# A change to a kernel

A Trainium2 kernel in Tile. Each change is traced through the code before it is run; then its result is given, and at the end why.

## The inputs

From the reference program:

~~~python
D_MODEL = 1024
BATCH = 1
SEQ = 256
DEPTH = 1
CTX_LEN = 256
GRID_W = 64
POOL_WINDOWS = (2, 4, 8, 16)
POOL_GROUPS = len(POOL_WINDOWS)
POOL_GROUP_DIM = 128
POOL_WIDTH = POOL_GROUPS * POOL_GROUP_DIM
GLA_HEADS = 4
GLA_DK = D_MODEL // 2
GLA_DV = D_MODEL
GLA_HK = GLA_DK // GLA_HEADS
GLA_HV = GLA_DV // GLA_HEADS
GLA_GATE_RANK = 16
GLA_GATE_NORMALIZER = 16.0
GLA_CHUNK = 64
N_BRANCHES = 2
IN_WIDTHS = (POOL_WIDTH, GLA_DK, GLA_DK, GLA_DV, GLA_DV, N_BRANCHES * D_MODEL, 2 * GLA_GATE_RANK)
IN_SPLITS = tuple(int(s) for s in np.cumsum(IN_WIDTHS)[:-1])
D_IN = int(sum(IN_WIDTHS))
N_GROUPS = 4
EXPERTS_PER_GROUP = 8
N_EXPERTS = N_GROUPS * EXPERTS_PER_GROUP
TOP_K_IN_GROUP = 2
D_EXPERT = D_MODEL // 2
MOD_CHUNKS = 6
EPS = 1e-6
kernel_name = 'hybrid_pool_gla_hmoe_dit_block'
_drawn_inputs = setup_inputs
def setup_inputs(seed: int = 0) -> dict:
    key = jax.random.key(seed)
    ks = jax.random.split(key, 32)
    d = D_MODEL
    def nrm(k, shape, scale):
        return jax.random.normal(k, shape, jnp.float32) * scale
    return {
        'x': nrm(ks[0], (BATCH, SEQ, d), 1.0),
        'c': nrm(ks[1], (BATCH, d), 1.0),
        'ctx': nrm(ks[2], (BATCH, CTX_LEN, d), 1.0),
        'c_ctx': nrm(ks[3], (d,), 1.0),
        'w_mod': nrm(ks[4], (DEPTH, d, MOD_CHUNKS * d), 0.5 * d ** -0.5),
        'b_mod': nrm(ks[5], (DEPTH, MOD_CHUNKS * d), 0.02),
        'norm1_g': 1.0 + nrm(ks[6], (DEPTH, d), 0.05),
        'norm2_g': 1.0 + nrm(ks[7], (DEPTH, d), 0.05),
        'w_in': nrm(ks[8], (DEPTH, d, D_IN), d ** -0.5),
        'gla_a2_f': nrm(ks[9], (DEPTH, GLA_GATE_RANK, GLA_DK), GLA_GATE_RANK ** -0.5),
        'gla_ab_f': nrm(ks[10], (DEPTH, GLA_DK), 0.5),
        'gla_a2_b': nrm(ks[11], (DEPTH, GLA_GATE_RANK, GLA_DK), GLA_GATE_RANK ** -0.5),
        'gla_ab_b': nrm(ks[12], (DEPTH, GLA_DK), 0.5),
        'gla_onorm_g': 1.0 + nrm(ks[13], (DEPTH, GLA_HV), 0.05),
        'pool_w': nrm(ks[14], (DEPTH, POOL_GROUPS, POOL_GROUP_DIM, POOL_GROUP_DIM), POOL_GROUP_DIM ** -0.5),
        'pool_scale': 1.0 + nrm(ks[15], (DEPTH, POOL_WIDTH), 0.1),
        'w_pool_br': nrm(ks[16], (DEPTH, POOL_WIDTH, d), POOL_WIDTH ** -0.5),
        'w_gla_br': nrm(ks[17], (DEPTH, GLA_DV, d), GLA_DV ** -0.5),
        'w_o': nrm(ks[18], (DEPTH, d, d), d ** -0.5),
        'router_grp_w': nrm(ks[19], (DEPTH, d, N_GROUPS), d ** -0.5),
        'router_grp_b': nrm(ks[20], (DEPTH, N_GROUPS), 0.01),
        'router_exp_w': nrm(ks[21], (DEPTH, d, N_EXPERTS), d ** -0.5),
        'router_exp_b': nrm(ks[22], (DEPTH, N_EXPERTS), 0.01),
        'moe_w1': nrm(ks[23], (DEPTH, N_EXPERTS, d, D_EXPERT), d ** -0.5),
        'moe_w3': nrm(ks[24], (DEPTH, N_EXPERTS, d, D_EXPERT), d ** -0.5),
        'moe_w2': nrm(ks[25], (DEPTH, N_EXPERTS, D_EXPERT, d), D_EXPERT ** -0.5),
        'final_norm_g': 1.0 + nrm(ks[26], (d,), 0.05),
    }
def setup_inputs(seed=0):
    import zlib
    import numpy as np
    out = dict(_drawn_inputs(seed))
    spreads = {}
    factors = {'c_ctx': 3.588,
     'norm1_g': 3.633,
     'norm2_g': 2.764,
     'gla_a2_f': 3.818,
     'gla_ab_f': 2.772,
     'gla_a2_b': 3.94,
     'gla_ab_b': 2.713,
     'gla_onorm_g': 7.151,
     'pool_scale': 3.369,
     'router_grp_b': 8.0,
     'router_exp_b': 41.199}
    for name, (base, spread) in spreads.items():
        noise = np.random.default_rng([zlib.crc32(name.encode()), seed]).standard_normal(out[name].shape)
        drawn = base * np.exp(spread * noise) if base else spread * noise
        out[name] = jnp.asarray(drawn.astype(out[name].dtype))
    for name, factor in factors.items():
        out[name] = (out[name] * factor).astype(out[name].dtype)
    return out
~~~

## The kernel

This version passes the check below. Parts that the changes do not touch are left out, as marked.

~~~python
from contextlib import ExitStack
import concourse.bass as bass
import concourse.tile as tile
from concourse import mybir
from concourse._compat import with_exitstack
F32 = mybir.dt.float32
F32R = mybir.dt.float32r
U32 = mybir.dt.uint32
I32 = mybir.dt.int32
AF = mybir.ActivationFunctionType
ALU = mybir.AluOpType
AX = mybir.AxisListType
D = 1024
T = 256
KT = 8
H = 4
NE = 32
CAP = 64
EPS = 1e-6
BIG = 3.0e38
NS = 22
LANES = {"r": 20, "m": 2, "g": 0}
SPARE = {"r": 1, "m": 0, "g": 0}
C_ID, C_U, C_SLOT, C_IO, C_KW = 0, 128, 256, 320, 328
C_MF, C_MB, C_PB, C_SC, C_W = 328, 456, 584, 1096, 1609
class _Dry:
    shape = ()
    def __getattr__(self, name):
        return self
    def __call__(self, *args, **kwargs):
        return _Dry()
    def __getitem__(self, key):
        return self
    def __enter__(self):
        return self
    def __exit__(self, *args):
        return False
# ... lines 38 to 77 left out
):
    nc = tc.nc
    pe, act, dve, pool = nc.tensor, nc.scalar, nc.vector, nc.gpsimd
    slots = ctx.enter_context(tc.tile_pool(name="slots", bufs=1, side="left"))
    keep = ctx.enter_context(tc.tile_pool(name="keep", bufs=1, side="left"))
    work = ctx.enter_context(tc.tile_pool(name="work", bufs=2, side="left"))
    psum = ctx.enter_context(tc.tile_pool(name="psum", bufs=1, space=bass.MemoryType.PSUM, side="left"))
# ... lines 85 to 87 left out
    def event(*what):
        if events is not None:
            events.append(what)
            return
        while count["open"]:
            todo = [i for i in heads.values() if i < len(queue) and starts[i] <= count["event"]]
            if len(todo) == 0:
                break
            issue(min(todo))
        count["event"] += 1
    def slot(name, shape=(2048,), dt=F32, lane="r", load=False):
        if not load:
            event("alloc", lane)
        if events is not None:
            t = _Dry()
            t.lane = lane
            return t
        i = free_s[lane].pop(0)
        t = slots.tile([128] + list(shape), dt, name=name, tag=f"s{i}")
        held[id(t)] = (free_s[lane], i, t, lane)
        return t
    def move(n, a, b):
        for _ in range(n):
            event("alloc", a)
            if events is None:
                free_s[b].append(free_s[a].pop(0))
            event("release", b)
    def bank(name, lst=None):
        lst = free_m if lst is None else lst
        i = lst.pop(0)
        t = psum.tile([128, 512], F32, name=name, tag=f"b{i}")
        held[id(t)] = (lst, i, t, None)
        return t
    def give(t):
        lst, i, _, lane = held.pop(id(t))
        lst.append(i)
        return lane
    def release(*ts):
        for t in ts:
            if events is not None and id(t) not in held:
                event("release", t.lane)
                continue
            lane = give(t)
            if lane is not None:
                event("release", lane)
    def sb(p, shape, name, dt=F32, tag=None):
        return p.tile(shape, dt, name=name, tag=tag or name)
    def sg_tile():
        return work.tile([128, 512], F32, name="sg", tag="sg", bufs=3)
# ... lines 137 to 140 left out
    def plan(key, src, kk, lane="r"):
        queue.append((key, src, kk, lane))
    def plan_mod(r, k):
        plan(("mod", r, k), wm[:, k, r * 2048:(r + 1) * 2048], 1, "m")
    def plan_first(p):
        for half in (1, 0):
            plan(("first", half, p), wm[:, :, half * D + 256 * p:half * D + 256 * p + 256], 8)
            if half and p == 0:
                plan_fixed("small2", lambda: put_small(3, 8))
        plan(("qu", p), wi[:, 2 * p:2 * p + 2, 0:D], 2)
    def plan_in(c0, hfs=(0, 1)):
        for hf in hfs:
            plan((c0, hf), wi[:, hf * 4:hf * 4 + 4, c0:c0 + 512], 4)
    def plan_cols(w, name):
        v = w.rearrange("(k p) n -> p k n", p=128)
        for n in range(2):
            for hf in range(2):
                plan((name, n, hf), v[:, hf * 4:hf * 4 + 4, 512 * n:512 * n + 512], 4)
    def plan_rows(w, name, kts):
        v = w.rearrange("(k p) n -> p k n", p=128)
        for hf in range(kts // 2):
            plan((name, hf), v[:, hf * 2:hf * 2 + 2, :], 2)
    def plan_expert(e, parts):
        for j in parts:
            w, kts = ((moe_w1, 8), (moe_w3, 8), (moe_w2, 4))[j]
            wv = w[e].rearrange("(p k) n -> p (k n)", k=kts)
            for hf in range(2):
                plan(("e", e, j, hf), wv[:, hf * 2048:hf * 2048 + 2048], 1)
# ... lines 169 to 184 left out
    def need(key):
        event("need", index(key))
        return _Dry() if events is not None else loaded[key]
    def done(key):
        if events is None:
            give(loaded.pop(key))
        event("done", index(key))
    def index(key):
        if not places:
            places.update((q[0], i) for i, q in enumerate(queue))
        return places[key]
    mods = [(r, k) for r in (1, 2) for k in range(KT)]
    def plan_mods(n):
        for _ in range(n):
            if len(mods):
                plan_mod(*mods.pop(0))
    def plan_tok(a, name):
        plan(name, a.rearrange("(t p) d -> p t d", p=128), 2)
    def plan_fixed(key, put):
        plan(key, put, 0)
    def put_gates():
        nc.sync.dma_start(out=wlr, in_=wi[:, :, 5632:5664])
        for g in range(4):
            nc.sync.dma_start(out=a2[32 * g:32 * g + 16, 0:512], in_=a2_f)
            nc.sync.dma_start(out=a2[32 * g + 16:32 * g + 32, 512:1024], in_=a2_b)
        nc.sync.dma_start(out=cb[:, 0:C_W - C_KW], in_=consts[:, C_KW:C_W])
    def put_small(a, b):
        for src, to, n in vecs[a:b]:
            if n:
                nc.sync.dma_start(out=to, in_=src.rearrange("o (a b) -> (o a) b", b=128))
            else:
                nc.sync.dma_start(out=cst, in_=src)
    def put_norm():
        nc.sync.dma_start(out=obc, in_=onorm_g.to_broadcast([128, 256]))
    def put_router():
        nc.sync.dma_start(out=wr[:, :, 0:4], in_=rg_w.rearrange("(k p) n -> p k n", p=128))
        nc.sync.dma_start(out=wr[:, :, 4:36], in_=re_w.rearrange("(k p) n -> p k n", p=128))
        nc.sync.dma_start(out=rb[:, 0:4], in_=rg_b)
        nc.sync.dma_start(out=rb[:, 4:36], in_=re_b)
# ... lines 224 to 264 left out
    cst = sb(keep, [128, C_KW], "cst")
# ... lines 266 to 275 left out
    ident = cst[:, C_ID:C_ID + 128]
# ... lines 277 to 285 left out
    cps, ps = bank("cols_ps"), bank("cols_ps", free_p)
# ... lines 287 to 300 left out
    NOSYNC = mybir.DependencyInfo(mybir.DependencyClass.NoSync, mybir.DependencyReason.DATA)
    def after(later, first):
        tc.add_manual_dep(later.ins, first.ins.name, NOSYNC, reason="table sets")
    def ln_exp_set(*behind):
        p = act.preload_act_table_set("natural_log_exp_and_others")
        for b in behind:
            after(p, b)
        return p
    lnexp = ln_exp_set(silu_c)
    def refined(r, ss, n, name):
        m, q = (sb(keep, list(ss.shape), name + i) for i in "mq")
        dve.tensor_scalar(out=m, in0=ss, scalar1=-0.5 / n, scalar2=-0.5 * EPS, op0=ALU.mult, op1=ALU.add)
        dve.tensor_tensor(out=q, in0=r, in1=r, op=ALU.mult)
        dve.tensor_tensor(out=q, in0=q, in1=m, op=ALU.mult)
        dve.scalar_tensor_tensor(out=r, in0=q, scalar=1.5, in1=r, op0=ALU.add, op1=ALU.mult)
    def rstd_of(ss, n, name):
        r = sb(keep, list(ss.shape), name)
        i = act.activation(out=r, in_=ss, func=AF.Ln, bias=epst, scale=1.0 / n)
        j = act.activation(out=r, in_=r, func=AF.Exp, scale=-0.5)
        refined(r, ss, n, name)
        return r, i, j
    def normed(xr, name, junk):
        ss = sb(keep, [128, 2], name + "s")
        for t in range(2):
            act.activation(out=junk, in_=xr[:, t, :], func=AF.Square, accum_out=ss[:, t:t + 1])
        rs, i, _ = rstd_of(ss, D, name + "r")
        after(i, lnexp)
        for t in range(2):
            dve.tensor_scalar(out=xr[:, t, :], in0=xr[:, t, :], scalar1=rs[:, t:t + 1], scalar2=None, op0=ALU.mult)
    def turned(xr, k2, lst):
        tp = bank("tp", lst)
        for k in (2 * k2, 2 * k2 + 1):
            for t in range(2):
                o = 256 * (k % 2) + 128 * t
                pe.transpose(out=tp[:, o:o + 128], in_=xr[:, t, 128 * k:128 * k + 128], identity=ident)
        return tp
    def modulated(tp, k2, u, hh):
        hf = sa[:, 512 + 512 * (k2 % 3):1024 + 512 * (k2 % 3)]
        for k in (2 * k2, 2 * k2 + 1):
            us = slice(256 * (k % 2), 256 * (k % 2) + 256)
            act.activation(out=hf[:, us], in_=tp[:, us], func=AF.Identity, scale=amul[:, u, k:k + 1],
                           bias=mcol[:, 0, u, k:k + 1])
            dve.tensor_copy(out=hh[0][:, k, :], in_=hf[:, us])
            dve.tensor_tensor(out=hh[1][:, k, :], in0=hf[:, us], in1=hh[0][:, k, :].bitcast(F32), op=ALU.subtract)
        release(tp)
# ... lines 346 to 351 left out
    def first_cols(half, p, ps):
        w = need(("first", half, p))
        hs = slice(256 * half, 256 * half + 256)
        with tc.high_priority():
            for k in range(KT):
                g = 32 * (k % 4)
                pe.matmul(ps[g:g + 32, hs], scol[:, k, :], w[:, 256 * k:256 * k + 256],
                          start=(k < 4), stop=(k > 3), tile_position=(0, g))
            dve.tensor_copy(out=sa[:, hs], in_=ps[:, hs])
        done(("first", half, p))
    def scaled(p):
        tp, ps = turned(xn, p, free_m), bank("mod0")
        if p == 3:
            done("x0")
        first_cols(1, p, ps)
        return tp, ps
# ... lines 368 to 383 left out
    def split(src, m=512):
        hi, lo = [work.tile([128, 512], F32R, name=f"w_{i}", tag=f"w_{i}", bufs=4) for i in ("hi", "lo")]
        hi, lo = hi[:, 0:m], lo[:, 0:m]
        with tc.high_priority():
            act.copy(out=hi, in_=src)
            dve.tensor_tensor(out=lo, in0=src, in1=hi.bitcast(F32), op=ALU.subtract)
        return hi, lo
    def mm3(o, a, b, first, last):
        pe.matmul(o, a[0], b[0], start=first, stop=False)
        pe.matmul(o, a[0], b[1], start=False, stop=False)
        pe.matmul(o, a[1], b[0], start=False, stop=last)
# ... lines 395 to 407 left out
    def proj_tok(c0, tts, name):
        accs = [bank(name, free_p) for t in tts]
        for k in range(KT):
            t = need((c0, k // 4))
            w = split(t[:, (k % 4) * 512:(k % 4) * 512 + 512])
            for a, (hh, i) in zip(accs, tts):
                ts = slice(128 * i, 128 * i + 128)
                mm3(a, (hh[0][:, k, ts], hh[1][:, k, ts]), w, k == 0, k == KT - 1)
            if k % 4 == 3:
                done((c0, k // 4))
        return accs
    mstate = {"n": 0, "acc": None, "bc": []}
    def mod_next(n):
        for _ in range(n):
# ... lines 422 to 427 left out
            if k == 0:
                mstate["acc"] = slot("macc")
                pool.memset(mstate["acc"], 0.0)
                act.dma_start(out=mstate["acc"][0:1, :], in_=b_mod[:, 2048 * r:2048 * r + 2048])
            a = mstate["acc"]
            for b in (slice(0, 1024), slice(1024, 2048)):
                dve.scalar_tensor_tensor(out=a[:, b], in0=w[:, b], scalar=scol[:, k, 0:1], in1=a[:, b],
                                         op0=ALU.mult, op1=ALU.add)
            done(("mod", r, k))
    def mod_rows():
        bc = slot("bc")
        mstate["bc"].append(bc)
        for b in range(4):
            bs = slice(512 * b, 512 * b + 512)
            hi, lo = split(mstate["acc"][:, bs])
            ps = bank("mb", free_p)
            pe.matmul(ps, onesr, hi, start=True, stop=False)
            pe.matmul(ps, onesr, lo, start=False, stop=True)
            act.copy(out=bc[:, bs], in_=ps)
            release(ps)
        release(mstate["acc"])
    xts = ((hx, 0), (hx, 1))
    qu = slot("qu")
    qT = qu[:, 0:1024].rearrange("p (h t) -> p h t", h=H)
    um = qu.rearrange("p (t n) -> p t n", t=4)[:, 2:4, :]
    gs = slot("gs", (2, D))
    qa, ua, ga = ([bank(n, free_p) for _ in range(2)] for n in "qug")
    def add(accs, k, cols):
        w = split(cols)
        for t in range(2):
            ts = slice(128 * t, 128 * t + 128)
            mm3(accs[t], (hx[0][:, k, ts], hx[1][:, k, ts]), w, k == 0, k == KT - 1)
    shifted(0, *scaled(0))
    for p in range(4):
# ... lines 462 to 471 left out
        for i in range(2):
            add(ua, 2 * p + i, w[:, 1024 * i:1024 * i + 512])
        done(("qu", p))
        if p < 3:
            shifted(p + 1, *nxt)
        w = need((2560, p // 2))
        for k in (2 * p, 2 * p + 1):
            add(ga, k, w[:, 512 * (k % 4):512 * (k % 4) + 512])
        if p % 2:
            done((2560, p // 2))
    for h in range(H):
        act.activation(out=qT[:, h, :], in_=qa[h // 2][:, 256 * (h % 2):256 * (h % 2) + 256], func=AF.Copy,
                       scale=128.0 ** -0.5)
    for t in range(2):
        act.copy(out=um[:, t, :], in_=ua[t])
        act.copy(out=gs[:, t, 0:512], in_=ga[t])
    release(*qa, *ua, *ga)
    ctxt = need("ctx").rearrange("p (t d) -> p t d", t=2)
# ... lines 490 to 493 left out
    release(sa)
    heads["m"] = next(j for j, q in enumerate(queue) if q[3] == "m")
    kT = slot("kT", (H, 512))
    for h, a in enumerate(proj_feat(1024, (hx, hc), "k")):
        act.copy(out=kT[:, h, :], in_=a)
        release(a)
    need("gates")
    ps = bank("lr_ps")
    wl = work.tile([128, 512], F32R, name="w_hi", tag="w_hi", bufs=4)
    wv = wl.rearrange("p (k j n) -> p k j n", k=KT, j=2)
    act.copy(out=wv[:, :, 0, :], in_=wlr)
    dve.tensor_tensor(out=wv[:, :, 1, :], in0=wlr, in1=wv[:, :, 0, :].bitcast(F32), op=ALU.subtract)
    for u, uu in enumerate((hx, hc)):
        us = slice(256 * u, 256 * u + 256)
        for p, hh in enumerate(uu):
            for i in range(3):
                for g in range(2):
                    if i == 0:
                        pe.matmul(ps[64 + 32 * g:96 + 32 * g, us], wlr[:, 6 + g, :], hh[:, 6 + g, :].bitcast(F32),
                                  start=(p == 0), stop=(p == 1), tile_position=(0, 64 + 32 * g))
                for k in (2 * i, 2 * i + 1):
                    pe.matmul(ps[0:64, us], wl[:, 64 * k:64 * k + 64], hh[:, k, :],
                              start=(k == 0 and p == 0), stop=(k == 5 and p == 1), tile_position=(0, 0))
    act.copy(out=lr, in_=ps)
    release(ps)
    mod_next(2)
    zero = cb[:, C_SC - C_KW:C_SC - C_KW + 513]
    scm = (zero[:, 0:512], zero[:, 1:513])
    cmask = (cb[:, C_MF - C_KW:C_MF - C_KW + 128].bitcast(U32), cb[:, C_MB - C_KW:C_MB - C_KW + 128].bitcast(U32))
    dec = sb(keep, [128, H, 2, 4], "dec")
    gy, mark = {}, {}
    def gla_prep(h):
        Y = gy[h] = slot("gy", lane="g")
        YS = [Y[:, 1536 + 256 * d:1792 + 256 * d] for d in range(2)]
        pool.memset(Y[:, 1536:2048], 0.0)
        for d in range(2):
            ab = (abf, abb)[d][:, h:h + 1]
            X = slot("gx", lane="g")
            YQ, YK = Y[:, 256 * d:256 * d + 256], Y[:, 512 + 512 * d:1024 + 512 * d]
            e, la, cum = (X[:, 512 * i:512 * i + 512] for i in range(3))
            dif, ep, en = e, la[:, 0:256], la[:, 256:512]
            z = bank("z")
            pe.matmul(z, a2[:, 512 * d + 128 * h:512 * d + 128 * h + 128], lr, start=True, stop=True)
            act.activation(out=e, in_=z, func=AF.Abs, bias=ab)
            i = act.activation(out=e, in_=e, func=AF.Exp, scale=-1.0)
            if "set" in mark:
                after(i, mark["set"])
            act.activation(out=e, in_=e, func=AF.Ln, bias=1.0)
            act.activation(out=la, in_=z, func=AF.Relu, scale=-1.0, bias=nab[:, 4 * d + h:4 * d + h + 1])
            release(z)
            dve.scalar_tensor_tensor(out=la, in0=la, scalar=-1.0, in1=e, op0=ALU.mult, op1=ALU.subtract)
            st = 1 if d == 0 else -1
            dve.tensor_tensor_scan(cum[:, ::st], scm[d][:, ::st], la[:, ::st], 0.0, ALU.mult, ALU.add)
            lp = 63 if d == 0 else 0
            ex = cum[:, 0:T].rearrange("p (n i) -> p n i", i=64)
            dve.tensor_tensor(out=dif[:, 0:T].rearrange("p (n i) -> p n i", i=64),
                              in0=ex[:, :, lp:lp + 1].to_broadcast([128, 4, 64]), in1=ex, op=ALU.subtract)
            cl = 511 if d == 0 else 256
            dve.tensor_scalar(out=dif[:, T:512], in0=cum[:, T:512], scalar1=-1.0, scalar2=cum[:, cl:cl + 1],
                              op0=ALU.mult, op1=ALU.add)
            act.activation(out=ep, in_=cum[:, 0:T], func=AF.Exp, scale=1.0 / 16)
            act.activation(out=en, in_=cum[:, 0:T], func=AF.Exp, scale=-1.0 / 16)
            mark["exp"] = act.activation(out=dif, in_=dif, func=AF.Exp, scale=1.0 / 16)
            pool.tensor_copy(out=dec[:, h, d, :], in_=ep.rearrange("p (n i) -> p n i", i=64)[:, :, lp])
            dve.tensor_tensor(out=YQ, in0=qT[:, h, :], in1=ep, op=ALU.mult)
            dve.tensor_tensor(out=en, in0=kT[:, h, 0:T], in1=en, op=ALU.mult)
            dve.tensor_tensor(out=dif, in0=kT[:, h, :], in1=dif, op=ALU.mult)
            ps = bank("sc_ps")
            for t in range(2):
                ts = slice(128 * t, 128 * t + 128)
                pe.matmul(ps[:, ts], en[:, ts], YQ[:, ts], start=True, stop=True)
            for t in range(2):
                ts = slice(128 * t, 128 * t + 128)
                dve.copy_predicated(out=YS[d][:, ts], mask=cmask[d], data=ps[:, ts])
            release(ps)
            ps = bank("kr_ps")
            for t in range(4):
                pe.transpose(out=ps[:, 128 * t:128 * t + 128], in_=dif[:, 128 * t:128 * t + 128], identity=ident)
            act.copy(out=YK, in_=ps)
            release(ps, X)
        dve.tensor_tensor(out=YS[0], in0=YS[0], in1=YS[1], op=ALU.add)
    o_sb = slot("o_sb", (2, D))
    oss = sb(keep, [128, 2, H], "oss")
    def gla_main(h):
        hs = slice(256 * h, 256 * h + 256)
        Y, Z = gy.pop(h), slot("gz", lane="g")
        st = {}
        for d in range(2):
            YK = Y[:, 512 + 512 * d:1024 + 512 * d]
            ps = bank("s0_ps")
            for t in range(2):
                pe.matmul(ps[:, 0:256], YK[:, 256 + 128 * t:384 + 128 * t], v[1][:, t, hs], start=(t == 0),
                          stop=(t == 1))
            order = (0, 1, 2, 3) if d == 0 else (3, 2, 1, 0)
            for i, n in enumerate(order):
                st[d, n] = Z[:, 1024 * d + 256 * i:1024 * d + 256 * i + 256]
            act.copy(out=st[d, order[0]], in_=ps[:, 0:256])
            for i in range(3):
                n, m = order[i], order[i + 1]
                if i == 1:
                    release(ps)
                    ps = bank("u_ps")
                up = ps[:, 256 * ((i + 1) % 2):256 * ((i + 1) % 2) + 256]
                rs = slice(64 * (n % 2), 64 * (n % 2) + 64)
                pe.matmul(up, YK[rs, 128 * (n // 2):128 * (n // 2) + 128], v[0][rs, n // 2, hs],
                          start=True, stop=True)
                dve.scalar_tensor_tensor(out=st[d, m], in0=st[d, n], scalar=dec[:, h, d, n:n + 1], in1=up,
                                         op0=ALU.mult, op1=ALU.add)
            release(ps)
        ps = bank("o_ps")
        for t in range(2):
            oo = ps[:, 256 * t:256 * t + 256]
            pe.matmul(oo, Y[:, 1536 + 128 * t:1664 + 128 * t], v[0][:, t, hs], start=True, stop=False)
            for d in range(2):
                for n in (2 * t, 2 * t + 1):
                    rs = slice(64 * (n % 2), 64 * (n % 2) + 64)
                    pe.matmul(oo[rs, :], Y[:, 256 * d + 64 * n:256 * d + 64 * n + 64], st[d, n], start=False,
                              stop=(d == 1), tile_position=(0, 64 * (n % 2)))
            act.copy(out=o_sb[:, t, hs], in_=oo)
            act.activation(out=sj[:, 0:256], in_=oo, func=AF.Square, accum_out=oss[:, t, h:h + 1])
        release(ps, Y, Z)
    v = [slot(f"v{i}", (2, D)) for i in range(2)]
    def proj_v(n):
        for i, a in enumerate(proj_tok(1536 + 512 * n, ((hx, 0), (hx, 1), (hc, 0), (hc, 1)), "v")):
            act.copy(out=v[i // 2][:, i % 2, 512 * n:512 * n + 512], in_=a)
            release(a)
    def proj_g():
        need("norm")
        for t, a in enumerate(proj_tok(3072, xts, "g")):
            after(act.activation(out=gs[:, t, 512:1024], in_=a, func=AF.Silu), mark["exp"])
            release(a)
            mark["silu"] = act.activation(out=gs[:, t, 0:512], in_=gs[:, t, 0:512], func=AF.Silu)
            after(mark["silu"], mark["exp"])
        mark["set"] = ln_exp_set(mark["silu"])
        for t in range(2):
            dve.tensor_tensor(out=gs[:, t, :].rearrange("p (h e) -> p h e", e=256),
                              in0=gs[:, t, :].rearrange("p (h e) -> p h e", e=256),
                              in1=obc[:, None, :].to_broadcast([128, H, 256]), op=ALU.mult)
    def pool_mixer():
        pwt = qu[:, 0:512].rearrange("p (g e) -> p g e", g=4)
# ... lines 634 to 637 left out
        for g in range(4):
            pp = bank("pp")
            for t in range(2):
                pe.matmul(pp[:, 128 * t:128 * t + 128], um[:, t, 128 * g:128 * g + 128], pool_b[:, 128 * g:128 * g + 128],
                          start=True, stop=True)
            pT = sb(work, [128, T], "pT", tag="hid")
            act.copy(out=pT, in_=pp[:, 0:T])
            pe.matmul(pp[:, T:512], pwt[:, g, :], pT, start=True, stop=True)
            yf = sb(work, [128, T], "yf", tag="hid")
            act.activation(out=yf, in_=pp[:, T:512], func=AF.Copy, scale=psc[:, g:g + 1])
            release(pp)
            dve.tensor_copy(out=yph[:, g, :], in_=yf)
            dve.tensor_tensor(out=ypl[:, g, :], in0=yf, in1=yph[:, g, :].bitcast(F32), op=ALU.subtract)
        return yp2
    def tok_mm(name, hl, kts):
        accs = {(t, n): bank(name, free_p) for t in range(2) for n in range(2)}
        for q in range(kts):
            w = need((name, q // 2))
            for n in range(2):
                o = (q % 2) * 1024 + 512 * n
                ww = split(w[:, o:o + 512])
                for t in range(2):
                    ts = slice(128 * t, 128 * t + 128)
                    mm3(accs[t, n], (hl[0][:, q, ts], hl[1][:, q, ts]), ww, q == 0, q == kts - 1)
            if q % 2:
                done((name, q // 2))
        return accs
    NG = 5
# ... lines 666 to 686 left out
    for (t, n), a in tok_mm("wp", (yp2[:, 0], yp2[:, 1]), 4).items():
        act.copy(out=ypo[:, t, 512 * n:512 * n + 512], in_=a)
        release(a)
    release(yp2)
    gla_main(3)
    mod_next(5)
    move(NG, "g", "r")
    release(kT, *v, cb, qu)
    free_p.extend((free_m.pop(0), free_m.pop(0)))
    ot = [slot(f"ot{i}", (KT, T), F32R) for i in range(2)]
    def to_feat(src, hl, ks):
        for k in ks:
            tp = bank("tf")
            for t in range(2):
                pe.transpose(out=tp[:, 128 * t:128 * t + 128], in_=src[:, t, 128 * k:128 * k + 128], identity=ident)
            act.copy(out=hl[0][:, k, :], in_=tp[:, 0:T])
            dve.tensor_tensor(out=hl[1][:, k, :], in0=tp[:, 0:T], in1=hl[0][:, k, :].bitcast(F32), op=ALU.subtract)
            release(tp)
    def gated_out():
        ors, _, mark["ors"] = rstd_of(oss.rearrange("p t h -> p (t h)"), 256, "ors")
        for h in range(H):
            s_ = slice(256 * h, 256 * h + 256)
            for t in range(2):
                dve.scalar_tensor_tensor(out=o_sb[:, t, s_], in0=o_sb[:, t, s_], scalar=ors[:, 4 * t + h:4 * t + h + 1],
                                         in1=gs[:, t, s_], op0=ALU.mult, op1=ALU.mult)
            to_feat(o_sb, ot, (2 * h, 2 * h + 1))
        release(gs)
# ... lines 714 to 718 left out
    def gate(c0, n):
        out = []
        for a in proj_tok(c0 + 512 * n, xts, "gt"):
            out.append(sg_tile())
            mark["gate"] = act.activation(out=out[-1], in_=a, func=AF.Sigmoid)
            after(mark["gate"], mark["ors"])
            release(a)
        return out
    def gated(y, n, sg):
        ns = slice(512 * n, 512 * n + 512)
        for t in range(2):
            dve.tensor_tensor(out=y[:, t, ns], in0=y[:, t, ns], in1=sg[t], op=ALU.mult)
            if y is yg:
                dve.tensor_tensor(out=ypo[:, t, ns], in0=ypo[:, t, ns], in1=y[:, t, ns], op=ALU.add)
# ... lines 733 to 735 left out
        act.copy(out=yg[:, t, 512 * n:512 * n + 512], in_=a)
# ... lines 737 to 760 left out
        act.copy(out=hT, in_=tp)
# ... lines 762 to 781 left out
        ns = slice(512 * n, 512 * n + 512)
# ... lines 783 to 797 left out
        act.copy(out=hT, in_=tp)
# ... lines 799 to 802 left out
    def logits(t):
        r, i, _ = rstd_of(ss2[:, t, 0:1], D, f"rs2{t}")
        after(i, lnexp2)
        dve.scalar_tensor_tensor(out=lg[:, t, :], in0=lgs[t][:, 0:36], scalar=r, in1=lb, op0=ALU.mult, op1=ALU.add)
        release(lgs[t])
        return r
    def rows2(t, r):
        for n in range(2):
            act.activation(out=h2[:, t].rearrange("q k p -> q p k")[:, 64 * n:64 * n + 64],
                           in_=x1a[:, t, 512 * n:512 * n + 512].rearrange("q (p k) -> q p k", k=KT), func=AF.Copy, scale=r)
    def sm(shape, name):
        return sb(keep, [128] + shape, name)
# ... lines 815 to 820 left out
    def wide(a):
        return a[:, :, None].to_broadcast([128, 4, 8])
    def first_of(vals, m, oh, tmp4):
        dve.tensor_reduce(out=m, in_=vals, axis=AX.X, op=ALU.max)
        dve.tensor_tensor(out=oh, in0=vals, in1=wide(m), op=ALU.is_equal)
        dve.tensor_tensor(out=oh, in0=oh, in1=iota8[:, None, :].to_broadcast([128, 4, 8]), op=ALU.mult)
        dve.tensor_reduce(out=tmp4, in_=oh, axis=AX.X, op=ALU.min)
        dve.tensor_tensor(out=oh, in0=oh, in1=wide(tmp4), op=ALU.is_equal)
# ... lines 829 to 841 left out
    def places_of():
        sel = selm.rearrange("p t g e -> p t (g e)")
        rk = rk_ps[:, 0:64].rearrange("p (t e) -> p t e", t=2)
        pe.matmul(rk, upper, sel, start=True, stop=False)
        pe.matmul(rk[:, 1], ones, sel[:, 0], start=False, stop=True)
        dve.scalar_tensor_tensor(out=rank, in0=rk, scalar=1.0, in1=sel, op0=ALU.add, op1=ALU.mult)
# ... lines 848 to 850 left out
        after(dve.tensor_reduce(out=z, in_=gl, axis=AX.X, op=ALU.max), behind)
# ... lines 852 to 855 left out
        after(dve.tensor_tensor(out=d, in0=m2[:, t], in1=m1[:, t], op=ALU.subtract), behind)
# ... lines 857 to 893 left out
    def start_sum(t, n):
        acc[t, n] = bank("acc", free_p)
        i = pe.matmul(acc[t, n], ident, xt[:, t, 512 * n:512 * n + 512], start=True, stop=False)
        if t:
            after(i, mark["lg"])
# ... lines 899 to 927 left out
    def onehots(g):
        oh = work.tile([128, 2, 4, CAP], F32, name="oh", tag="w_lo", bufs=4)
        es = slice(4 * g, 4 * g + 4)
        for t in range(2):
            dve.tensor_tensor(out=oh[:, t], in0=slot64[:, None, :].to_broadcast([128, 4, CAP]),
                              in1=rank[:, t, es, None].to_broadcast([128, 4, CAP]), op=ALU.is_equal)
        return oh
    def weighted(g, oh):
        wo = [work.tile([128, 2, 3, CAP], F32, name="wo", tag="w_lo", bufs=4) for t in range(2)]
        es = slice(4 * g, 4 * g + 4)
        for t in range(2):
            ohf = oh[:, t].rearrange("p (a b) s -> p a b s", b=2)
            cf = comb[:, t].rearrange("p g e -> p (g e)")[:, es].rearrange("p (a b) -> p a b", b=2)
            for i in range(3):
                dve.tensor_tensor(out=wo[t][:, :, i, :], in0=ohf[:, :, i % 2, :],
                                  in1=cf[:, :, i % 2, None].to_broadcast([128, 2, CAP]), op=ALU.mult)
        return wo
    def gather(hot, xg, cs, kps=range(4)):
        for kp in kps:
# ... lines 947 to 959 left out
    def hots(oh, es=slice(0, 4)):
        return [oh[:, t, es].rearrange("p e s -> p (e s)") for t in range(2)]
    def slots_of():
        return [work.tile([128, 2, 4 * CAP], F32, name="xg", tag="w_hi", bufs=4) for _ in range(4)]
# ... lines 964 to 979 left out
        hs = sg_tile().rearrange("p (k n) -> p k n", k=4)
        hv = hp.rearrange("q (p k) -> q k p", k=4)
        act.copy(out=hs[:, 0:2], in_=hv[:, 0:2])
# ... lines 983 to 1008 left out
    def weights_t(wo_of):
        tp = bank("woT")
        for i in range(2):
            for t in range(2):
                pe.transpose(out=tp[:, 256 * i + 128 * t:256 * i + 128 * t + 128], in_=wo_of(t, i), identity=ident)
        wT = sg_tile()
        dve.tensor_copy(out=wT, in_=tp)
        release(tp)
        return wT
    def scatter(wT, last):
        for t in range(2):
            for n in range(2):
                pe.matmul(acc[t, n], wT[:, 256 * n + 128 * t:256 * n + 128 * t + 128],
                          yb[:, 512 * n:512 * n + 512], start=False, stop=last)
    xg = slots_of()
    gather(first_hot, xg, slice(0, CAP), (0, 1))
    prev = None
    def finish(p):
        e, hid, wo = p
        down(hid, e % 2, lambda j, hf: need(("e", e, j, hf)), lambda j, hf: done(("e", e, j, hf)))
    def spread(p):
        e, hid, wo = p
        if e % 2:
            pr = (e % 4) // 2
            wT = weights_t(lambda t, i: wo[t][:, pr, i:i + 2, :].rearrange("p i s -> p (i s)"))
            scatter(wT, e == NE - 1)
    for e in range(NE):
        g, el = divmod(e, 4)
        hp = hidden_mm(lambda k: xg[k // 2][:, k % 2, CAP * el:CAP * el + CAP],
                       lambda j, hf: need(("e", e, j, hf)), lambda j, hf: done(("e", e, j, hf)),
                       None if e else lambda: gather(first_hot, xg, slice(0, CAP), (2, 3)))
        if prev is None:
            oh = onehots(0)
            gather(hots(oh, slice(1, 4)), xg, slice(CAP, 4 * CAP))
        else:
            finish(prev)
        if el == 3 and e + 1 < NE:
# ... lines 1046 to 1058 left out
    if events is not None:
        events.insert(0, [None if q[2] == 0 else q[3] for q in queue])
        raise _Planned
    lnexp3 = ln_exp_set(last_silu[0])
    fbc = slot("fb")[:, 0:D]
    nc.sync.dma_start(out=fbc, in_=final_g.to_broadcast([128, D]))
    ob = [slot(f"ob{t}", (2, D)) for t in range(2)]
    def final_norm(rows, name, first=None):
        ss = sb(keep, [128, 2, 2], f"{name}s")
        rs = []
        for t in range(2):
            for n in range(2):
                act.activation(out=ob[t][:, 1, 512 * n:512 * n + 512], in_=rows(t, n), func=AF.Square,
                               accum_out=ss[:, t, n:n + 1])
            dve.tensor_tensor(out=ss[:, t, 0:1], in0=ss[:, t, 0:1], in1=ss[:, t, 1:2], op=ALU.add)
            r, i, _ = rstd_of(ss[:, t, 0:1], D, f"{name}{t}")
            rs.append(r)
            if first is not None:
                after(i, first)
        for t in range(2):
            for n in range(2):
                ns = slice(512 * n, 512 * n + 512)
                o = ob[t][:, 0, ns]
                dve.scalar_tensor_tensor(out=o, in0=rows(t, n), scalar=rs[t], in1=fbc[:, ns], op0=ALU.mult, op1=ALU.mult)
                nc.sync.dma_start(out=out[128 * t:128 * t + 128, ns], in_=o)
    final_norm(lambda t, n: acc[t, n], "fn", lnexp3)
    n_max = nc.values_load(cnt_i[0:1, 0:1], min_val=0, max_val=T)
    wx = [slot(f"wx{i}") for i in range(6)]
    xs = slot("xs", (2, D))
    with tc.If(n_max > CAP):
        for (t, n), a in acc.items():
            act.copy(out=xs[:, t, 512 * n:512 * n + 512], in_=a)
        with tc.For_i(0, NE, 1) as ei:
            for j, (w, kts) in enumerate(((moe_w1, 8), (moe_w3, 8), (moe_w2, 4))):
                wv = w.rearrange("e (p k) n -> p e (k n)", k=kts)
                for hf in range(2):
                    nc.sync.dma_start(out=wx[2 * j + hf],
                                      in_=wv[:, bass.ds(ei, 1), hf * 2048:hf * 2048 + 2048].rearrange("p o n -> p (o n)"))
            rc = sb(work, [128, 2, 1], "rc")
            cc = sb(work, [128, 2, 1], "cc")
            dve.tensor_copy(out=rc, in_=rank[:, :, bass.ds(ei, 1)])
            dve.tensor_copy(out=cc, in_=comb.rearrange("p t g e -> p t (g e)")[:, :, bass.ds(ei, 1)])
            for ch in range(1, T // CAP):
                dve.tensor_scalar(out=rc, in0=rc, scalar1=-float(CAP), scalar2=None, op0=ALU.add)
                oh = work.tile([128, 2, CAP], F32, name="oh", tag="w_lo", bufs=4)
                wo = work.tile([128, 2, 2, CAP], F32, name="wo", tag="w_lo", bufs=4)
# ... lines 1105 to 1113 left out
                xg = work.tile([128, 512], F32, name="xg", tag="w_hi", bufs=4)
                dve.tensor_tensor(out=xg.rearrange("p (k s) -> p k s", k=KT), in0=ps.rearrange("p (k s) -> p k s", k=KT),
                                  in1=sh2c[:, :, None].to_broadcast([128, KT, CAP]), op=ALU.add)
                release(ps)
                hp = hidden_mm(lambda k: xg[:, 64 * k:64 * k + 64], lambda j, hf: wx[2 * j + hf], lambda j, hf: None)
                hid = hidden_act(hp)
                down(hid, 0, lambda j, hf: wx[2 * j + hf], lambda j, hf: None)
                wT = weights_t(lambda t, i: wo[:, t].rearrange("p i s -> p (i s)"))
                for n in range(2):
                    rs = slice(64 * n, 64 * n + 64)
                    for t in range(2):
                        pe.matmul(acc[t, n], wT[rs, 128 * t:128 * t + 128], yb[rs, 512 * n:512 * n + 512],
                                  start=True, stop=True, tile_position=(64 * n, 0))
                for (t, n), a in acc.items():
                    o = xs[:, t, 512 * n:512 * n + 512]
                    dve.tensor_tensor(out=o, in0=o, in1=a, op=ALU.add)
        final_norm(lambda t, n: xs[:, t, 512 * n:512 * n + 512], "gn")
def _constants():
    import numpy as np
    p = np.arange(128)
    cst = np.zeros((128, C_W), np.float32)
    cst[:, C_ID:C_ID + 128] = np.eye(128)
    cst[:, C_U:C_U + 128] = p[:, None] < p[None, :]
    same = (p[:, None] // 64) == (p[None, :] // 64)
    cst[:, C_MF:C_MF + 128] = same & (p[:, None] <= p[None, :])
    cst[:, C_MB:C_MB + 128] = same & (p[:, None] >= p[None, :])
    i = p % 64
    for g, w in enumerate((2, 4, 8, 16)):
        lo, hi = np.clip(i - w // 2, 0, 64), np.clip(i + w // 2, 0, 64)
        inside = same & (i[:, None] >= lo[None, :]) & (i[:, None] < hi[None, :])
        m = np.where(inside, 1.0 / (hi - lo)[None, :], 0.0) - np.eye(128)
        cst[:, C_PB + 128 * g:C_PB + 128 * g + 128] = m
    cst[:, C_SLOT:C_SLOT + 64] = np.arange(64) + 1.0
    z = np.ones(513, np.float32)
    z[[0, 64, 128, 192, 256, 512]] = 0.0
    cst[:, C_SC:C_SC + 513] = z
    cst[:, C_IO:C_IO + 8] = np.arange(8) - 100.0
    return cst
_INS = ['x', 'c', 'ctx', 'c_ctx', 'w_mod', 'b_mod', 'norm1_g', 'norm2_g', 'w_in', 'gla_a2_f', 'gla_ab_f', 'gla_a2_b',
        'gla_ab_b', 'gla_onorm_g', 'pool_w', 'pool_scale', 'w_pool_br', 'w_gla_br', 'w_o', 'router_grp_w',
        'router_grp_b', 'router_exp_w', 'router_exp_b', 'moe_w1', 'moe_w3', 'moe_w2', 'final_norm_g']
_SQUEEZE = ('x', 'ctx', 'w_mod', 'w_in', 'gla_a2_f', 'gla_a2_b', 'pool_w', 'w_pool_br', 'w_gla_br', 'w_o',
            'router_grp_w', 'router_exp_w', 'moe_w1', 'moe_w3', 'moe_w2')
_OUTS = [((256, 1024), 'float32')]
def kernel(**inputs):
    import numpy as _np
    import concourse.bacc as _bacc
    import concourse.tile as _tile
    from concourse import mybir as _mybir
    from concourse.bass_utils import run_bass_kernel_spmd as _run
    nc = _bacc.Bacc("TRN2", target_bir_lowering=False, num_devices=1)
    arrays, args = {}, []
    for name in _INS + ['consts']:
        a = _constants() if name == 'consts' else _np.ascontiguousarray(inputs[name])
        if name in _SQUEEZE:
            a = a.reshape(a.shape[1:])
# ... lines 1170 to 1172 left out
        args.append(nc.dram_tensor(f"in_{name}_dram", a.shape, _mybir.dt.from_np(a.dtype), kind="ExternalInput").ap())
    for i, (shape, dtype) in enumerate(_OUTS):
        dt = _mybir.dt.from_np(_np.dtype(dtype))
        args.append(nc.dram_tensor(f"out_{i}_dram", shape, dt, kind="ExternalOutput").ap())
# ... lines 1177 to 1188 left out
~~~

## The check

Each version is built for the chip and then run in the instruction-level simulator with its race detector on. The run must end, and the outputs must be finite and agree with the reference within bounds. A version can fail by a data race, a semaphore race, a deadlock, NaN or inf, wrong values, a read of memory that it has not written, or a refusal by the build. The simulator fills memory that was never written with NaN and refuses most reads of bytes that still belong to an earlier tile. Tile gives a tile its slot at its first write; tiles of one tag take their slots in the order in which the code first writes them, while other ready work may be reordered; a deadlock over slots is found when the kernel is built.

## Change 1, to the kernel above

~~~diff
--- before.py
+++ after.py
@@ -520,7 +520,7 @@
     zero = cb[:, C_SC - C_KW:C_SC - C_KW + 513]
     scm = (zero[:, 0:512], zero[:, 1:513])
     cmask = (cb[:, C_MF - C_KW:C_MF - C_KW + 128].bitcast(U32), cb[:, C_MB - C_KW:C_MB - C_KW + 128].bitcast(U32))
-    dec = sb(keep, [128, H, 2, 4], "dec")
+    dec = sb(keep, [128, H, 2], "dec")
     gy, mark = {}, {}
     def gla_prep(h):
         Y = gy[h] = slot("gy", lane="g")
@@ -529,9 +529,9 @@
         for d in range(2):
             ab = (abf, abb)[d][:, h:h + 1]
             X = slot("gx", lane="g")
-            YQ, YK = Y[:, 256 * d:256 * d + 256], Y[:, 512 + 512 * d:1024 + 512 * d]
+            YQ, YK = Y[:, 256 * d:256 * d + 256], Y[:, 512 + 384 * d:896 + 384 * d]
             e, la, cum = (X[:, 512 * i:512 * i + 512] for i in range(3))
-            dif, ep, en = e, la[:, 0:256], la[:, 256:512]
+            rem, ep, kp, qp = e[:, 0:384], la[:, 0:256], la[:, 256:512], X[:, 1536:1792]
             z = bank("z")
             pe.matmul(z, a2[:, 512 * d + 128 * h:512 * d + 128 * h + 128], lr, start=True, stop=True)
             act.activation(out=e, in_=z, func=AF.Abs, bias=ab)
@@ -544,32 +544,39 @@
             dve.scalar_tensor_tensor(out=la, in0=la, scalar=-1.0, in1=e, op0=ALU.mult, op1=ALU.subtract)
             st = 1 if d == 0 else -1
             dve.tensor_tensor_scan(cum[:, ::st], scm[d][:, ::st], la[:, ::st], 0.0, ALU.mult, ALU.add)
-            lp = 63 if d == 0 else 0
-            ex = cum[:, 0:T].rearrange("p (n i) -> p n i", i=64)
-            dve.tensor_tensor(out=dif[:, 0:T].rearrange("p (n i) -> p n i", i=64),
-                              in0=ex[:, :, lp:lp + 1].to_broadcast([128, 4, 64]), in1=ex, op=ALU.subtract)
-            cl = 511 if d == 0 else 256
-            dve.tensor_scalar(out=dif[:, T:512], in0=cum[:, T:512], scalar1=-1.0, scalar2=cum[:, cl:cl + 1],
+            mid, last, cl, t0 = ((63, 127, 511, 0), (64, 128, 256, 128))[d]
+            ex = cum[:, 0:T].rearrange("p (n i) -> p n i", i=128)
+            dve.tensor_tensor(out=kp.rearrange("p (n i) -> p n i", i=128), in0=ex,
+                              in1=ex[:, :, mid:mid + 1].to_broadcast([128, 2, 128]), op=ALU.subtract)
+            dve.tensor_scalar(out=rem[:, 0:128], in0=cum[:, t0:t0 + 128], scalar1=-1.0, scalar2=cum[:, last:last + 1],
                               op0=ALU.mult, op1=ALU.add)
-            act.activation(out=ep, in_=cum[:, 0:T], func=AF.Exp, scale=1.0 / 16)
-            act.activation(out=en, in_=cum[:, 0:T], func=AF.Exp, scale=-1.0 / 16)
-            mark["exp"] = act.activation(out=dif, in_=dif, func=AF.Exp, scale=1.0 / 16)
-            pool.tensor_copy(out=dec[:, h, d, :], in_=ep.rearrange("p (n i) -> p n i", i=64)[:, :, lp])
+            dve.tensor_scalar(out=rem[:, 128:384], in0=cum[:, T:512], scalar1=-1.0, scalar2=cum[:, cl:cl + 1],
+                              op0=ALU.mult, op1=ALU.add)
+            act.activation(out=qp, in_=kp, func=AF.Exp, scale=1.0 / 16)
+            act.activation(out=kp, in_=kp, func=AF.Exp, scale=-1.0 / 16)
+            act.activation(out=rem, in_=rem, func=AF.Exp, scale=1.0 / 16)
+            mark["exp"] = act.activation(out=ep, in_=cum[:, 0:T], func=AF.Exp, scale=1.0 / 16)
+            pool.tensor_copy(out=dec[:, h, d:d + 1], in_=ep[:, last:last + 1])
+            dve.tensor_tensor(out=qp, in0=qT[:, h, :], in1=qp, op=ALU.mult)
+            dve.tensor_tensor(out=kp, in0=kT[:, h, 0:T], in1=kp, op=ALU.mult)
+            dve.tensor_tensor(out=rem[:, 0:128], in0=kT[:, h, t0:t0 + 128], in1=rem[:, 0:128], op=ALU.mult)
+            dve.tensor_tensor(out=rem[:, 128:384], in0=kT[:, h, T:512], in1=rem[:, 128:384], op=ALU.mult)
+            ps = bank("sc_ps")
+            own, far = slice(64 * d, 64 * d + 64), slice(64 - 64 * d, 128 - 64 * d)
+            pv, sv = (a.rearrange("p (t n) -> p t n", t=2) for a in (ps[:, 0:T], YS[d]))
+            for t in range(2):
+                for rs, ns in ((own, slice(0, 128)), (far, far)):
+                    pe.matmul(pv[rs, t, ns], kp[:, 128 * t:128 * t + 128][:, rs], qp[:, 128 * t:128 * t + 128][:, ns],
+                              start=True, stop=True, tile_position=(0, rs.start))
+            for rs, ns in ((own, slice(0, 128)), (far, far)):
+                for t in range(2):
+                    dve.copy_predicated(out=sv[rs, t, ns], mask=cmask[d][rs, ns], data=pv[rs, t, ns])
+            release(ps)
             dve.tensor_tensor(out=YQ, in0=qT[:, h, :], in1=ep, op=ALU.mult)
-            dve.tensor_tensor(out=en, in0=kT[:, h, 0:T], in1=en, op=ALU.mult)
-            dve.tensor_tensor(out=dif, in0=kT[:, h, :], in1=dif, op=ALU.mult)
-            ps = bank("sc_ps")
-            for t in range(2):
-                ts = slice(128 * t, 128 * t + 128)
-                pe.matmul(ps[:, ts], en[:, ts], YQ[:, ts], start=True, stop=True)
-            for t in range(2):
-                ts = slice(128 * t, 128 * t + 128)
-                dve.copy_predicated(out=YS[d][:, ts], mask=cmask[d], data=ps[:, ts])
-            release(ps)
             ps = bank("kr_ps")
-            for t in range(4):
-                pe.transpose(out=ps[:, 128 * t:128 * t + 128], in_=dif[:, 128 * t:128 * t + 128], identity=ident)
-            act.copy(out=YK, in_=ps)
+            for t in range(3):
+                pe.transpose(out=ps[:, 128 * t:128 * t + 128], in_=rem[:, 128 * t:128 * t + 128], identity=ident)
+            act.copy(out=YK, in_=ps[:, 0:384])
             release(ps, X)
         dve.tensor_tensor(out=YS[0], in0=YS[0], in1=YS[1], op=ALU.add)
     o_sb = slot("o_sb", (2, D))
@@ -579,36 +586,24 @@
         Y, Z = gy.pop(h), slot("gz", lane="g")
         st = {}
         for d in range(2):
-            YK = Y[:, 512 + 512 * d:1024 + 512 * d]
+            YK = Y[:, 512 + 384 * d:896 + 384 * d]
+            st[d, d], st[d, 1 - d] = (Z[:, 512 * d + 256 * i:512 * d + 256 * i + 256] for i in range(2))
             ps = bank("s0_ps")
             for t in range(2):
-                pe.matmul(ps[:, 0:256], YK[:, 256 + 128 * t:384 + 128 * t], v[1][:, t, hs], start=(t == 0),
+                pe.matmul(ps[:, 0:256], YK[:, 128 + 128 * t:256 + 128 * t], v[1][:, t, hs], start=(t == 0),
                           stop=(t == 1))
-            order = (0, 1, 2, 3) if d == 0 else (3, 2, 1, 0)
-            for i, n in enumerate(order):
-                st[d, n] = Z[:, 1024 * d + 256 * i:1024 * d + 256 * i + 256]
-            act.copy(out=st[d, order[0]], in_=ps[:, 0:256])
-            for i in range(3):
-                n, m = order[i], order[i + 1]
-                if i == 1:
-                    release(ps)
-                    ps = bank("u_ps")
-                up = ps[:, 256 * ((i + 1) % 2):256 * ((i + 1) % 2) + 256]
-                rs = slice(64 * (n % 2), 64 * (n % 2) + 64)
-                pe.matmul(up, YK[rs, 128 * (n // 2):128 * (n // 2) + 128], v[0][rs, n // 2, hs],
-                          start=True, stop=True)
-                dve.scalar_tensor_tensor(out=st[d, m], in0=st[d, n], scalar=dec[:, h, d, n:n + 1], in1=up,
-                                         op0=ALU.mult, op1=ALU.add)
+            pe.matmul(ps[:, 256:512], YK[:, 0:128], v[0][:, d, hs], start=True, stop=True)
+            act.copy(out=st[d, d], in_=ps[:, 0:256])
+            dve.scalar_tensor_tensor(out=st[d, 1 - d], in0=st[d, d], scalar=dec[:, h, d:d + 1], in1=ps[:, 256:512],
+                                     op0=ALU.mult, op1=ALU.add)
             release(ps)
         ps = bank("o_ps")
         for t in range(2):
             oo = ps[:, 256 * t:256 * t + 256]
+            ts = slice(128 * t, 128 * t + 128)
             pe.matmul(oo, Y[:, 1536 + 128 * t:1664 + 128 * t], v[0][:, t, hs], start=True, stop=False)
             for d in range(2):
-                for n in (2 * t, 2 * t + 1):
-                    rs = slice(64 * (n % 2), 64 * (n % 2) + 64)
-                    pe.matmul(oo[rs, :], Y[:, 256 * d + 64 * n:256 * d + 64 * n + 64], st[d, n], start=False,
-                              stop=(d == 1), tile_position=(0, 64 * (n % 2)))
+                pe.matmul(oo, Y[:, 256 * d + 128 * t:256 * d + 128 * t + 128], st[d, t], start=False, stop=(d == 1))
             act.copy(out=o_sb[:, t, hs], in_=oo)
             act.activation(out=sj[:, 0:256], in_=oo, func=AF.Square, accum_out=oss[:, t, h:h + 1])
         release(ps, Y, Z)
@@ -1135,8 +1130,8 @@
     cst[:, C_ID:C_ID + 128] = np.eye(128)
     cst[:, C_U:C_U + 128] = p[:, None] < p[None, :]
     same = (p[:, None] // 64) == (p[None, :] // 64)
-    cst[:, C_MF:C_MF + 128] = same & (p[:, None] <= p[None, :])
-    cst[:, C_MB:C_MB + 128] = same & (p[:, None] >= p[None, :])
+    cst[:, C_MF:C_MF + 128] = (p[:, None] <= p[None, :])
+    cst[:, C_MB:C_MB + 128] = (p[:, None] >= p[None, :])
     i = p % 64
     for g, w in enumerate((2, 4, 8, 16)):
         lo, hi = np.clip(i - w // 2, 0, 64), np.clip(i + w // 2, 0, 64)
@@ -1145,7 +1140,7 @@
         cst[:, C_PB + 128 * g:C_PB + 128 * g + 128] = m
     cst[:, C_SLOT:C_SLOT + 64] = np.arange(64) + 1.0
     z = np.ones(513, np.float32)
-    z[[0, 64, 128, 192, 256, 512]] = 0.0
+    z[[0, 128, 256, 512]] = 0.0
     cst[:, C_SC:C_SC + 513] = z
     cst[:, C_IO:C_IO + 8] = np.arange(8) - 100.0
     return cst
~~~

### Trace

1. Hunks in order.
- `dec` shrinks from [128, H, 2, 4] to [128, H, 2], in `keep`.
- `gla_prep` views: `YK` becomes 384 wide at 512+384d. `rem` is `e[:, 0:384]`, `kp` is `la[:, 256:512]`, and `qp` is `X[:, 1536:1792]`.
- `gla_prep` arithmetic: chunks of 128 with a reference column `mid`, a different exponent order, score matmuls in 64-row pieces, partial predicated copies, three transposes.
- `gla_main`: one bank per direction, two states per direction in `Z`, full 128-row output matmuls.
- `_constants`: `C_MF` and `C_MB` lose `same`; scan zeros sit at 0, 128, 256, 512.

2. Do the `Y` and `X` ranges stay disjoint? In `Y`: YQ is 0:256 and 256:512, YK is 512:896 and 896:1280, and YS is 1536:2048. The slot has 2048 columns. In `X`: e 0:512, la 512:1024, cum 1024:1536, qp 1536:1792. No range overlaps another that is live at the same time. `kp` and `ep` reuse `la` after the scan has read it, and `rem` reuses `e` after the `scalar_tensor_tensor` that reads `e`. These are overlaps within one tile, and Tile orders them by its access history. Closed.

3. Scan resets. Forward uses `zero[0:512]`, which resets at 0, 128 and 256. Backward uses `zero[1:513]`, so position j takes z[j+1] and resets at 127, 255 and 511. The context, 256:512, has no inner reset in either direction. That matches two 128-token chunks and one 256-token context.

4. Reference columns. For d=0: mid=63, last=127, cl=511, t0=0. For d=1: mid=64, last=128, cl=256, t0=128. Backward, `cum[128]` is the whole sum of chunk 1 (tokens 128..255), the chunk that the backward pass takes first. `rem[:, 0:128]` = last − cum[t0:t0+128], 128 columns on both sides. `rem[:, 128:384]` takes cum[256:512], 256 on both sides. `kp` as [128, 2, 128] is `ex` minus a broadcast of column mid of each chunk. All shapes agree.

5. In-place order: `act.activation(out=qp, in_=kp, ... scale=1.0 / 16)` reads `kp` before `act.activation(out=kp, in_=kp, ... scale=-1.0 / 16)` overwrites it. Could the second move ahead of the first? It is a write after a read of the same bytes, which Tile tracks. `ep` is read by the Pool copy into `dec` and by the later YQ product, and `X` is released only after both are written in the code. Closed.

6. Can the exponentials overflow where the old ones did not? The old `en` was exp(−cum/16) over up to 64 steps. The new `qp` grows for d=0, i<63, across at most 63 steps, and `kp` grows for j>63 across at most 64 (63 to 127). For d=1, `qp` grows across 64..127 and `kp` across 0..64, again at most 64. The dangerous product is growing `kp` with growing `qp`: for d=0, j in 64:128 with i in 0:64. The pairs are `((own, slice(0, 128)), (far, far))`, with own=0:64 and far=64:128, so that block is never computed. For d=1, own=64:128 and far=0:64, and the missing block is j in 0:64 with i in 64:128, also growing by growing. In the computed masked part (d=0, j>i, both in own or both in far), the product is exp((cum_i − cum_j)/16) over at most 63 steps, the magnitude of the old masked part. The range does not get worse.

7. Are needed scores dropped? d=0 needs j<=i: the missing block has j>=64>i. d=1 needs j>=i: the missing block has j<64<=i. Neither is needed. `C_MF` is p<=f and `C_MB` is p>=f with p the key row, consistent with `kp` as lhsT. The masks keep their columns in `cb`, and the printed users of them are only `cmask`. `same` still serves the pool matrices.

8. Legality of the score matmul. lhsT is 128 x 64, the output is 64 partitions at rs.start of 0 or 64, and `tile_position=(0, rs.start)` agrees with that start partition. The Trainium skill's TensorE page asks for exactly that agreement. Row groups are the same for both column tiles, so the different-row-tile hazard does not arise. Every matmul here is a one-shot with start=True, so clearing bits destroys no partial sum.

9. Does the copy read unwritten PSUM? Written for d=0: rows 0:64 all columns and rows 64:128 columns 64:128 of each t. The copy loop reads `pv[rs, t, ns]` over the same pairs. Output `sv`, mask `cmask[d][rs, ns]` and data all start at partition 0 or 64 and have shape [64, 128] or [64, 64]. The untouched block of YS keeps 0 from `pool.memset(Y[:, 1536:2048], 0.0)`, and the later sum of YS[0] and YS[1] reads full rows. Closed by the memset.

10. Key transposes. Three 128-blocks fill ps[:, 0:384], and the copy reads just those. YK then holds the main chunk at 0:128 and the context at 128:384.

11. `gla_main`, d=0: the context state uses YK[128:256] and YK[256:384] with v[1][:, 0] and v[1][:, 1], then ps[:, 256:512] gets YK[0:128] with v[0][:, 0]. Could that third start=True split the two-matmul group? It clears the bank's bits, as the PSUM page says, but it follows the stop matmul in the code, and that page says matmuls complete in program order. Same-bank writes to one tile are kept in queue order by Tile. The finished data at 0:256 is kept, since only bits are cleared.

12. States. d=0: st[0,0]=Z[0:256], st[0,1]=Z[256:512]. d=1: st[1,1]=Z[512:768], st[1,0]=Z[768:1024]. For d=1 the update uses v[0][:, 1], matching t0=128, and dec = exp(cum[128]/16). st[1,0] is the state entering chunk 0. In the output loop `st[d, t]` with YQ columns 256d+128t multiplies exp(cum_i/16)·q by the entering state. t=0: st[0,0], st[1,0]. t=1: st[0,1], st[1,1]. All four were written, each 256 wide. The intra term has start=True, the last (d=1) stop.

13. Slots and banks. `gla_main` now takes one bank fewer per direction, and each is released before the next is popped. `free_m` rotates differently, but `held` keeps the lists disjoint. Slot events are unchanged, so the dry plan still matches. The dry pass only slices and unpacks generators over real tuples; `rs.start` is a real integer. `mark["exp"]` is the last Exp of a prep, still on ScalarE, so the Silu ordering edge still covers it.

14. Precision. Cum values now run over 128 steps instead of 64 in the main tokens; the context already ran over 256. Rounding of a sum near 1000, divided by 16, is a few 1e-6, so exp moves little. A router near-tie is the residual risk. ScalarE and VectorE partly read one bank (the state copy and the update), which Tile serializes by bank.

15. Weighing: no fault found. The riskiest new access is the piecewise score block with one quarter never written. It closes because the predicated copy walks the same (rs, ns) pairs and the memset covers the rest. The forecast is a pass, with a small remainder for numeric bounds.

Verdict before the run: it passes the check (chance of passing: 90 in 100).

### Result

The version passed the check.

## Why change 1 passed

A near version produced NaN or inf:

~~~text
NonfiniteError: sc_ps_1521 has 2 nonfinite elements, 0.01220703125%
~~~

From that version to this one:

~~~diff
--- before.py
+++ after.py
@@ -563,10 +563,13 @@
             dve.tensor_tensor(out=rem[:, 128:384], in0=kT[:, h, T:512], in1=rem[:, 128:384], op=ALU.mult)
             ps = bank("sc_ps")
+            own, far = slice(64 * d, 64 * d + 64), slice(64 - 64 * d, 128 - 64 * d)
+            pv, sv = (a.rearrange("p (t n) -> p t n", t=2) for a in (ps[:, 0:T], YS[d]))
             for t in range(2):
-                ts = slice(128 * t, 128 * t + 128)
-                pe.matmul(ps[:, ts], kp[:, ts], qp[:, ts], start=True, stop=True)
-            for t in range(2):
-                ts = slice(128 * t, 128 * t + 128)
-                dve.copy_predicated(out=YS[d][:, ts], mask=cmask[d], data=ps[:, ts])
+                for rs, ns in ((own, slice(0, 128)), (far, far)):
+                    pe.matmul(pv[rs, t, ns], kp[:, 128 * t:128 * t + 128][:, rs], qp[:, 128 * t:128 * t + 128][:, ns],
+                              start=True, stop=True, tile_position=(0, rs.start))
+            for rs, ns in ((own, slice(0, 128)), (far, far)):
+                for t in range(2):
+                    dve.copy_predicated(out=sv[rs, t, ns], mask=cmask[d][rs, ns], data=pv[rs, t, ns])
             release(ps)
             dve.tensor_tensor(out=YQ, in0=qT[:, h, :], in1=ep, op=ALU.mult)
~~~

The version holds because the score block never pairs two growing factors. `qp` is exp((cum_i − cum_mid)/16) and `kp` is its inverse. For d=0 with `mid` 63, `qp` grows for i below 63 and `kp` for j above 63. Rows 64:128 by columns 0:64 would therefore hold exp((cum_i − cum_j)/16) across as many as 127 steps of gate sum.

The pairs `((own, slice(0, 128)), (far, far))` skip that quarter. For d=1 they skip rows 0:64 by columns 64:128. The new masks would reject both quarters anyway. The blocks that are computed span at most 63 steps in their growing, masked part.

The near version used one full matmul for each 128-token block, `kp[:, ts], qp[:, ts]`, and was stopped on `sc_ps_1521`. 2 elements are 0.01220703125% of 16384, one 128 by 128 block. The message names no positions, but the lines that differ remove only the skipped quarter's products, and the version that still computes all the others passed, so the 2 elements lie in that quarter. The mask would not have copied that quarter, but the check rejects a nonfinite value on the way.

Three things keep the piecewise block safe. The predicated copy walks the same pairs, `pool.memset(Y[:, 1536:2048], 0.0)` supplies its zeros, and `tile_position=(0, rs.start)` matches the output's start partition, as the Trainium skill's TensorE page requires. The span rule comes from the code.

On a chip. No chip run of this version is shown, and a pass in the simulator leaves that open.

The trace in hindsight. The forecast was right. Step 6 decided it: it named the growing-by-growing quarter for both directions and showed that the pairs never compute it, and the near version's message bears that out. Steps 7 and 9 closed the other half, that nothing needed is dropped and nothing unwritten is read. Recounted: 63 and 64 steps for the factors, 384 columns for `YK`, and one bank fewer per direction in `gla_main`. Step 14 rested on a guess, "a sum near 1000"; no printed line gives that size. The pass settles its doubt about numeric bounds in the simulator.

To carry over. When a decayed score product is factored around a middle reference column, find the quarter where both factors grow and check that it is never computed, since a mask applied afterwards does not stop a nonfinite value in PSUM from failing this check. Then check that the copy reads only the written pieces and that the rest was zeroed.
